# A change to a kernel

A Trainium2 kernel in raw Bass. Each change is traced through the code before it is run; then its result is given, and at the end why.

## The inputs

From the reference program:

~~~python
D_MODEL = 1024
BATCH = 1
SEQ = 512
DEPTH = 2
DEC_BATCH = 8
DEC_SEQ = 8
PAST_LEN = 2048
PAGE_SIZE = 128
N_A_LAYERS = DEPTH // 2
N_B_LAYERS = DEPTH - N_A_LAYERS
SSM_GROUP = 16
SSM_GROUPS = D_MODEL // SSM_GROUP
SSM_STATE = 64
N_HEADS = 8
HEAD_DK = 64
HEAD_DV = 2 * HEAD_DK
D_FF = -(-(-(-8 * D_MODEL // 3)) // 256) * 256
Q_BLOCK = 128
EPS = 1e-6
DT_MIN = 1e-3
DT_MAX = 1e-1
ATTN_SCALE = HEAD_DK ** -0.5
F32 = jnp.float32
kernel_name = 'yoco_s5_diffattn_adaln_step'
~~~

The reference program's inputs, by name, type and shape:

~~~text
x_prompt: float32 [1, 512, 1024]
x_sample: float32 [8, 8, 1024]
state_ssm_re: float32 [1, 8, 64, 64]
state_ssm_im: float32 [1, 8, 64, 64]
cache_k: float32 [160, 128, 8, 2, 64]
cache_v: float32 [160, 128, 8, 128]
page_table: int32 [8, 16]
c_prompt: float32 [1, 1024]
c_sample: float32 [8, 1024]
norm_mix: float32 [2, 1024]
w_ada_mix: float32 [2, 1024, 3072]
b_ada_mix: float32 [2, 3072]
norm_ffn: float32 [2, 1024]
w_ada_ffn: float32 [2, 1024, 3072]
b_ada_ffn: float32 [2, 3072]
ffn_w13: float32 [2, 1024, 5632]
ffn_w2: float32 [2, 2816, 1024]
ssm_lam_re: float32 [1, 64, 64]
ssm_lam_im: float32 [1, 64, 64]
ssm_log_step: float32 [1, 64]
ssm_b_re: float32 [1, 64, 64, 16]
ssm_b_im: float32 [1, 64, 64, 16]
ssm_c_re: float32 [1, 64, 16, 64]
ssm_c_im: float32 [1, 64, 16, 64]
ssm_d: float32 [1, 1024]
ssm_w_glu: float32 [1, 1024, 2048]
norm_kv: float32 [1024]
w_ada_kv: float32 [1024, 2048]
b_ada_kv: float32 [2048]
w_kv: float32 [1024, 2048]
k_norm: float32 [2, 64]
w_q: float32 [1, 1024, 1024]
q_norm: float32 [1, 2, 64]
diff_lambda: float32 [1, 4, 64]
subln: float32 [1, 128]
w_o: float32 [1, 1024, 1024]
~~~

## The kernel

This version passes the check below. Parts that the changes do not touch are left out, as marked.

~~~python
from contextlib import ExitStack
import math
import concourse.bass as bass
from concourse import mybir
ALU = mybir.AluOpType
ACT = mybir.ActivationFunctionType
F32 = mybir.dt.float32
F32R = mybir.dt.float32r
I32 = mybir.dt.int32
AX_X = mybir.AxisListType.X
ds = bass.ds
P = 128
# ... lines 13 to 18 left out
class Steps:
    def __init__(self, eng, sem):
        self.eng, self.sem, self.start, self.k = eng, sem, 0, 0
    def __call__(self, ins):
        ins.then_inc(self.sem, 1)
        self.k += 1
        self.eng.wait_ge(self.sem, self.start + self.k)
# ... lines 26 to 40 left out
def yoco_step(nc, a, out):
    SEQ, D = a["x_prompt"].shape[1:]
    DB, DS = a["x_sample"].shape[:2]
    G, N, PP = a["ssm_b_re"].shape[1:]
# ... lines 45 to 48 left out
    T = SEQ + DB * DS
    HALF = T // 2
    KD = D // P
    FT = DFF // P
    CH = DS
    NCH = T // CH
    PCH = SEQ // CH
    J = G // 2
    TAU = CH + 1
    C9 = 1 + DB
    SCALE = DK ** -0.5
    LAM_INIT = 0.8 - 0.6 * math.exp(-0.3 * 1)
    QB = SEQ // P
    LAG = 2
    NBUF = LAG + 1
# ... lines 64 to 71 stand in the diff
    USES, seen = {}, [0, 0]
    for name, n in PLAN:
        USES[name] = tuple(seen)
        seen[0] += H * (QB + 1) if n is None else (n + 1) // 2
        seen[1] += H * QB if n is None else n // 2
    COUNT = {"ada0": 24, "ada1": 24, "ada2": 16, "ada3": 24, "ada4": 24, "glu": 16, "up0": 2 * FT,
             "down0": 4 * KD, "kv": 16, "q": 8, "wo": 8, "up1": 2 * FT, "down1": 4 * KD}
# ... lines 79 to 100 left out
    x = keep("x", [P, KD, T])
    raw = keep("raw", [P, 4, 8, P])
    vec = keep("vec", [P, 3 * P])
    cond = keep("cond", [P, KD, 32])
    add4 = keep("add4", [P, C9])
    mod = keep("mod", [P, 5, 24, C9])
    gain = keep("gain", [P, 5, KD, C9])
    t1 = keep("t1", [P, 2, T])
# ... lines 109 to 111 left out
    sqt = keep("sqt", [P, HALF])
    ident = keep("ident", [P, P])
    ones = keep("ones", [P, P])
# ... lines 115 to 118 left out
    mark = keep("mark", [P, 12])
# ... lines 120 to 122 left out
    KB = 1024
# ... lines 124 to 127 left out
    vmat = wh[:, 0:2 * CH * J * PP].rearrange("p (r j s q) -> p r j s q", r=2, j=J, s=CH)
# ... lines 129 to 139 left out
    xtok = share("xtok", [P, 2, D], o + 6 * KB)
# ... lines 141 to 149 left out
    bbar = share("bbar", [P, 2, J, PP], o + 4 * KB)
# ... lines 151 to 154 left out
    pw = share("pw", [P, TAU, 2, J], o)
# ... lines 156 to 159 left out
    tA = share("tA", [P, J * PP], o + 9 * KB)
    tB = share("tB", [P, J * PP], o + 11 * KB)
# ... lines 162 to 200 left out
    ps = nc.alloc_psum_tensor("ps", [P, 8, BANK], F32)
    u_scr = nc.dram_tensor("u_scr", [D, CH, NCH], F32, kind="Internal").ap()
    y_scr = nc.dram_tensor("y_scr", [D, CH, NCH], F32, kind="Internal").ap()
    k_scr = nc.dram_tensor("k_scr", [PP, G, P], F32, kind="Internal").ap()
    with ExitStack() as ctx:
        def sem(name):
            return ctx.enter_context(nc.semaphore(name))
        full = [sem(f"full{s}") for s in range(2)]
        free = [sem(f"free{s}") for s in range(2)]
        raw_full = [sem(f"raw_full{s}") for s in range(4)]
        raw_done = [sem(f"raw_done{s}") for s in range(4)]
        in_small, in_x, in_b = sem("in_small"), [sem("in_x0"), sem("in_x1")], sem("in_b")
        dve_step, act_step, pool_step = sem("dve_step"), sem("act_step"), sem("pool_step")
        consts, v3_built = sem("consts"), sem("v3_built")
        x_ready, sq_ready, root_ready = sem("x_ready"), sem("sq_ready"), sem("root_ready")
        cond_ready, dt_ready, sincos_in, sincos_out = sem("cond_ready"), sem("dt_ready"), sem("sincos_in"), sem("sincos_out")
        mod_ready, bbar_ready, cpow_ready, v_ready = sem("mod_ready"), sem("bbar_ready"), sem("cpow_ready"), sem("v_ready")
        t1_ready, t2_sample, t2_ready, h_high, h_ready = sem("t1_ready"), sem("t2_sample"), sem("t2_ready"), sem("h_high"), sem("h_ready")
        t2_prompt = sem("t2_prompt")
        u_got, kmat_zero, kmat_got = sem("u_got"), sem("kmat_zero"), sem("kmat_got")
        u_put, k_put = [sem("u_put0"), sem("u_put1")], [sem("k_put0"), sem("k_put1")]
        y_put, y_got, hs_ready, hfin_ready = [sem("y_put0"), sem("y_put1")], [sem("y_got0"), sem("y_got1")], sem("hs_ready"), sem("hfin_ready")
        hout_ready, yu_ready = sem("hout_ready"), sem("yu_ready")
        slab_high, slab_read = sem("slab_high"), sem("slab_read")
        e_ready, g_high, g_ready, rows_ready = sem("e_ready"), sem("g_high"), sem("g_ready"), sem("rows_ready")
        sq_head, root_head, head_ready = sem("sq_head"), sem("root_head"), sem("head_ready")
        tok_ready, tok_put, vtok_ready = sem("tok_ready"), [sem("tok_put0"), sem("tok_put1")], sem("vtok_ready")
        head_in, s_max, e_done, w_done, wt_done, pv_out = sem("head_in"), sem("s_max"), sem("e_done"), sem("w_done"), sem("wt_done"), sem("pv_out")
        k_full, v_full = [sem(f"k_full{s}") for s in range(4)], [sem(f"v_full{s}") for s in range(4)]
        k_turned, kt_ready, scored, s_copied, v_used, w_ready, w_turned, wt_copied, o_copied, o_turned = sem("k_turned"), sem("kt_ready"), sem("scored"), sem("s_copied"), sem("v_used"), sem("w_ready"), sem("w_turned"), sem("wt_copied"), sem("o_copied"), sem("o_turned")
        kn_ready, vn_full, new_scored, m_ready, m_turned, d_ready, m_spread, s_low, e_full, l_ready, l_spread, l_read, vn_used, o_ready = (
# ... lines 232 to 238 stand in the diff
            eng.wait_ge(full[s], uses(phase, s, i) + 1)
        def wait_set(phase, s, i=0):
            n = uses(phase, s, i)
            if not (isinstance(n, int) and n == 0):
                nc.tensor.wait_ge(free[s], n)
        def halves(t):
            return t.rearrange("p (a b) -> p a b", a=2)
        dtok = [a["x_prompt"][0, i * P:(i + 1) * P, :] for i in range(QB)] + [
            a["x_sample"].rearrange("b t d -> (b t) d")]
        NTOK = [P] * QB + [DB * DS]
        def slab_source(name):
            kp = "(k p) n -> p k n"
            w = {"ada0": a["w_ada_mix"][0], "ada1": a["w_ada_ffn"][0], "ada2": a["w_ada_kv"],
                 "ada3": a["w_ada_mix"][1], "ada4": a["w_ada_ffn"][1], "glu": a["ssm_w_glu"][0],
# ... lines 253 to 257 left out
        def _(sp):
            def small(dst, src):
                sp.dma_start(dst, src).then_inc(in_small, 16)
            rows = "l (k p) -> (l k) p"
            small(v1[0:8, :], a["c_prompt"].rearrange(rows, p=P))
            small(v1[8:72, :], a["c_sample"].rearrange(rows, p=P))
            small(v1[72:88, :], a["norm_mix"].rearrange(rows, p=P))
            small(v1[88:104, :], a["norm_ffn"].rearrange(rows, p=P))
            small(v1[104:112, :], a["norm_kv"].rearrange("(k p) -> k p", p=P))
            small(v1[112:120, :], a["ssm_d"].rearrange(rows, p=P))
            small(v1[120:121, :], a["k_norm"].rearrange("(o m) d -> o (m d)", o=1))
            small(v1[121:122, :], a["q_norm"].rearrange("o m d -> o (m d)"))
            small(v1[122:123, :], a["subln"])
            small(v2[0:48, :], a["b_ada_mix"].rearrange(rows, p=P))
            small(v2[48:96, :], a["b_ada_ffn"].rearrange(rows, p=P))
            small(v2[96:112, :], a["b_ada_kv"].rearrange("(k p) -> k p", p=P))
            small(v3[0:32, :], a["ssm_lam_re"][0].rearrange("(j g) n -> j (g n)", g=2))
            small(v3[32:64, :], a["ssm_lam_im"][0].rearrange("(j g) n -> j (g n)", g=2))
            small(lst[64:96, :], a["ssm_log_step"][0].rearrange("(j g) -> j g", g=2))
            for r, name in enumerate(("state_ssm_re", "state_ssm_im")):
                for k in range(2):
                    small(hraw[:, r, k, :], a[name][0, 4 * k:4 * k + 4].rearrange("b (j g) n -> (b j) (g n)", g=2))
            small(lrow[:, :, :].rearrange("p k d -> p (k d)"), a["diff_lambda"].rearrange("o k d -> o (k d)").to_broadcast([P, 4 * DK]))
            small(pages[:, :], a["page_table"].rearrange("(o b) p -> o (b p)", o=1))
            sp.dma_start(xtok[:, 0, :], dtok[0]).then_inc(in_x[0], 16)
            sp.dma_start(xtok[:, 1, :], dtok[1]).then_inc(in_x[1], 16)
# ... lines 284 to 321 left out
            for layer in range(2):
# ... lines 323 to 329 left out
                for s in range(2):
                    sp.wait_ge(free[s], USES["ohead"][s])
# ... lines 332 to 348 left out
        def _(pe):
            mm = nc.tensor.matmul
# ... lines 351 to 364 left out
            last.then_inc(full[0], 1)
            for i in range(QB + 1):
                s = i % 2
                wait_set("x", s, i // 2)
                pe.wait_ge(in_x[s], 16 * (i // 2 + 1))
                for k in range(KD):
                    last = turn(ps[:, 4 * s + k // 4, (k % 4) * P:(k % 4) * P + NTOK[i]],
                                xtok[0:NTOK[i], s, k * P:(k + 1) * P], NTOK[i])
                last.then_inc(full[s], 1)
            def ada(n):
                name = f"ada{n}"
                pe.wait_ge(cond_ready, 2)
                with pe.Fori(0, COUNT[name] // 8) as i:
                    for s in range(2):
                        unit = i * 2 + (SLABS[name] // 4 + s)
                        wait_set(name, s, i)
                        for j in range(4):
                            pe.wait_ge(raw_full[j], (unit + 1) * 16)
                            for k in range(KD):
                                g = k % 4
                                last = mm(ps[32 * g:32 * g + 32, 4 * s, j * P:(j + 1) * P], cond[:, k, :], raw[:, j, k, :],
                                          start=(k < 4), stop=(k >= 4))
                            last.then_inc(raw_done[j], 1)
                        pe.wait_ge(rows_ready, unit + 1)
                        for j in range(4):
                            last = mm(ps[:, 4 * s + 1, j * C9:(j + 1) * C9], t2[:, s, j * P:(j + 1) * P], add4[:, :],
                                      start=True, stop=True)
                        last.then_inc(full[s], 1)
# ... lines 393 to 399 stand in the diff
            def dense(name, ready=None):
                units, slabs, per = DENSE[name]
                n0, S = SLABS[name], len(slabs)
                g0 = n0 - SLABS["glu"]
                src = gr if name.startswith("down") else hr
                kfirst = {"glu": 0, "up0": 8, "kv": 16, "q": 24, "wo": 32, "up1": 40}.get(name)
                with pe.Fori(0, units // per) as i:
                    for u in range(per):
                        s = u % 2
                        wait_set(name, s, i * (per // 2) + u // 2)
                        for j, (tile, k0, nk) in enumerate(slabs):
# ... lines 411 to 413 left out
                            for k in range(nk):
# ... lines 415 to 418 left out
                                for w, v in ((0, 0), (0, 1), (1, 0)):
                                    for h in range(2):
                                        first = k0 + k == 0 and (w, v) == (0, 0)
                                        end = j == S - 1 or slabs[j + 1][0] != tile
                                        last = mm(ps[:, 4 * s + 2 * tile + h, 0:HALF], ws[:, wslot, w, k, :],
# ... lines 424 to 431 stand in the diff
                s = u % 2
                wait_set("ssm_k", s, u // 2)
                for i in range(4):
                    g2, jj = i // 2, i % 2
                    q = slice(g2 * N, (g2 + 1) * N)
                    for r in range(2):
                        for t in range(4):
                            j = u * 8 + jj * 4 + t
# ... lines 440 to 446 stand in the diff
                for jj in range(8):
                    for r in range(2):
                        i = jj * 2 + r
# ... lines 450 to 458 stand in the diff
                wait_set("ssm_w", s, u // 2)
                for jj in range(8):
                    j = u * 8 + jj
                    for r in range(2):
                        for g2 in range(2):
                            at = (jj % 2) * 2 * NCH + r * NCH
# ... lines 465 to 472 stand in the diff
                s = u % 2
                wait_set("ssm_y", s, u // 2)
                for i in range(16):
                    g2, jj = i // 8, i % 8
# ... lines 477 to 479 left out
                    mm(dst, kmat[:, 2 * j + g2, :], uch[:, 2 * j + g2, :], start=True, stop=False)
                    for r in range(2):
                        last = mm(dst, cpow[q, j, r, 1:TAU, :].rearrange("p t q -> p (t q)"), hs[q, 0:NCH, r, j],
                                  start=False, stop=(r == 1))
                last.then_inc(full[s], 1)
            wait_set("ssm_h", 0)
            pe.wait_ge(hfin_ready, 1)
            for r in range(2):
                turn(ps[0:J, r, 0:P], hs[:, NCH, r, :], P)
# ... lines 489 to 494 stand in the diff
            dense("up0")
            dense("down0")
            norm(2)
            dense("kv")
            dense("q")
            def heads(name, m, n0):
                with pe.Fori(0, H // 2) as i:
                    for s in range(2):
                        wait_set(name, s, i)
                        pe.wait_ge(sq_head, n0 + s + 1 + 2 * i)
                        for h in range(2):
                            last = mm(ps[:, 4 * s + h, 0:HALF], m[:, :], t1[:, s, h * HALF:(h + 1) * HALF],
                                      start=True, stop=True)
                        last.then_inc(full[s], 1)
            pe.wait_ge(blocks_ready, 1)
            heads("khead", blockd, 0)
            heads("qhead", blockd, 8)
            for n, (name, src) in enumerate((("ktok", kT), ("vtok", vTf))):
                if n == 0:
                    pe.wait_ge(head_ready, 8)
                for i in range(QB + 1):
                    s = i % 2
                    wait_set(name, s, i // 2)
                    for h in range(H):
                        last = turn(ps[0:NTOK[i], 4 * s + h // 4, (h % 4) * P:(h % 4 + 1) * P],
                                    src[:, h, i * P:i * P + NTOK[i]])
                    last.then_inc(full[s], 1)
            with pe.Fori(0, H) as h:
                pe.wait_ge(head_in, h + 1)
                for i in range(QB):
                    w = (i + 1) * P
                    wait_set("attn", 0, h * (QB + 1) + i)
                    for m in range(2):
                        q = slice(m * DK, (m + 1) * DK)
                        last = mm(ps[:, m, 0:w], qh[q, i * P:w], kh[q, 0:w], start=True, stop=True)
                    last.then_inc(full[0], 1)
                    wait_set("attn", 1, h * QB + i)
                    pe.wait_ge(w_done, h * QB + i + 1)
                    for k in range(i + 1):
                        last = turn(ps[:, 4, k * P:(k + 1) * P], e01[:, 0, k * P:(k + 1) * P])
                    last.then_inc(full[1], 1)
                wait_set("attn", 0, h * (QB + 1) + QB)
                wait_set("attn", 1, h * QB + QB)
                for k in range(QB):
                    last = mm(ps[:, 0, k * P:SEQ], vh[:, k, :], wtT[:, k, k * P:SEQ], start=(k == 0), stop=(k == QB - 1))
                last.then_inc(full[0], 1)
            for s in range(2):
                pe.wait_ge(free[s], USES["ohead"][s])
# ... lines 543 to 651 left out
            pe.wait_ge(x_ready, 4 * KD)
            for i in range(QB + 1):
                s = i % 2
                wait_set("y", s, i // 2)
                for k in range(KD):
                    last = turn(ps[0:NTOK[i], 4 * s + k // 4, (k % 4) * P:(k % 4 + 1) * P],
                                x[:, k, i * P:i * P + NTOK[i]])
                last.then_inc(full[s], 1)
# ... lines 660 to 665 left out
        def cols(n, part, k, lo, hi):
            return mod[:, n, ds(part * KD + k, 1), lo:hi].rearrange("p a c -> p (a c)")
        def by_token(v):
            return v.unsqueeze(2).to_broadcast([P, DB, DS])
# ... lines 670 to 682 left out
        def _(act):
            A = nc.scalar.activation
            step = Steps(act, act_step)
            for r, name in enumerate(("ssm_c_re", "ssm_c_im")):
                for g in range(2):
                    for k in range(4):
                        act.dma_start(craw[:, r, k, g * N:(g + 1) * N],
                                      a[name][0, 16 * k:16 * k + 16].rearrange("(j g) p n -> g j p n", g=2)[g]
# ... lines 691 to 699 stand in the diff
            A(cond[:, :, 0:C9].rearrange("p k c -> p c k"), vec[:, 0:C9 * KD].rearrange("p (c k) -> p c k", c=C9), ACT.Silu
              ).then_inc(cond_ready, 1)
            A(tiny[:, 0], vec[:, 320:352], ACT.Exp).then_inc(sincos_out, 1)
            act.wait_ge(dt_ready, 2)
            A(neglam[:, :], lsum[:, 0:1], ACT.Exp)
            A(lsum[:, 2:3], lsum[:, 1:2], ACT.Exp).then_inc(sincos_out, 1)
            act.wait_ge(sincos_in, 1)
            A(tiny[:, 6], tiny[:, 1], ACT.Exp)
            A(tiny[:, 7], tiny[:, 4], ACT.Sin)
            A(tiny[:, 8], tiny[:, 5], ACT.Sin).then_inc(sincos_out, 1)
            def ada_out(n):
                with act.Fori(0, COUNT[f"ada{n}"] // 8) as i:
                    for s in range(2):
                        act.wait_ge(raw_done[3], i * 2 + (SLABS[f"ada{n}"] // 4 + s + 1))
                        A(t2[:, s, 0:BANK], ps[:, 4 * s, :], ACT.Copy).then_inc(rows_ready, 1)
                        wait_unit(act, f"ada{n}", s, i)
                        A(mod[:, n].rearrange("p m c -> p (m c)")[:, ds(i * (8 * C9) + s * (4 * C9), 4 * C9)],
                          ps[:, 4 * s + 1, 0:4 * C9], ACT.Copy).then_inc(free[s], 1)
            def root(n):
                wait_unit(act, f"norm{n}", 0)
                A(halves(rstd[:, :]), ps[:, 0:2, 0:HALF], ACT.Sqrt, bias=eps[:, 0:1], scale=1.0 / D).then_inc(free[0], 1)
            def apply(name):
                _, m, h0_ = APPLY[name]
                b0 = KD * ORDER.index(name)
                act.wait_ge(mod_ready, m + 1)
                with act.Fori(0, KD // 2) as i:
                    for s in range(2):
                        k = i * 2 + s
                        act.wait_ge(t1_ready, b0 + s + 1 + i * 2)
                        A(t2[:, s, 0:SEQ], t1[:, s, 0:SEQ], ACT.Identity, bias=cols(m, 0, k, 0, 1),
                          scale=gain[:, m, ds(k, 1), 0:1].rearrange("p a c -> p (a c)")).then_inc(t2_prompt, 1)
# ... lines 731 to 738 stand in the diff
                act.wait_ge(t1_ready, k + 1)
                if k >= 2:
                    act.wait_ge(u_put[s], 16 * (k // 2))
                A(chunks_prompt(t2[:, s, :]), t1[:, s, 0:SEQ].rearrange("p (c s) -> p c s", s=CH), ACT.Identity,
# ... lines 743 to 746 left out
            for s in range(2):
                act.wait_ge(u_put[s], 16 * (KD // 2))
            for s in range(CH):
                act.dma_start(uch[s * PP:(s + 1) * PP, :, :], u_scr.rearrange("(g p) s c -> s p g c", p=PP)[s]
                              ).then_inc(u_got, 16)
            for u in range(4):
                s = u % 2
                wait_unit(act, "ssm_k", s, u // 2)
                if u >= 2:
                    act.wait_ge(k_put[s], 16)
                for t in range(4):
                    done = A(krow[:, s].rearrange("p (j t g) m -> p t g j m", t=4, g=2)[:, t],
                             ps[32 * t:32 * t + PP, 4 * s:4 * s + 2, 0:2 * P].rearrange("p g (j m) -> p g j m", m=P), ACT.Copy)
                done.then_inc(free[s], 1)
                act.wait_ge(free[s], uses("ssm_k", s, u // 2) + 1)
                act.dma_start(k_scr[:, 16 * u:16 * u + 16, :], krow[:, s, :, :]).then_inc(k_put[s], 16)
            for s in range(2):
                act.wait_ge(k_put[s], 16 * 2)
            for u in range(4):
                s = u % 2
# ... lines 767 to 773 stand in the diff
                for r in range(2):
                    done = A(drive[:, :, r, 8 * u:8 * u + 8].rearrange("p c (b j) -> p b j c", j=2),
                             ps[:, 4 * s:4 * s + 4, 0:4 * NCH].rearrange("p b (j r c) -> p r b j c", j=2, r=2)[:, r], ACT.Copy)
                done.then_inc(free[s], 1)
# ... lines 778 to 785 stand in the diff
                for t in range(CH):
                    act.dma_start(y_scr.rearrange("(g p) t c -> t p g c", p=PP)[t, :, 16 * u:16 * u + 16, :],
                                  ysb[t * PP:(t + 1) * PP, s, :].rearrange("p (g c) -> p g c", c=NCH)).then_inc(y_put[s], 16)
            wait_unit(act, "ssm_h", 0)
            for r in range(2):
                A(hout[0:J, 3 * r, :], ps[0:J, r, 0:P], ACT.Copy)
                done = A(hout[:, 3 * r + 1:3 * r + 3, :].rearrange("p k m -> p (k m)"), ps[:, r, P:3 * P], ACT.Copy)
            done.then_inc(free[0], 1)
            act.wait_ge(free[0], uses("ssm_h", 0) + 1)
            for r in range(2):
                act.dma_start(out[2 + r][0, 0].rearrange("(j g) n -> j (g n)", g=2), hout[0:J, 3 * r, :]).then_inc(put, 16)
# ... lines 797 to 802 stand in the diff
            def split(m, late=0, nk=8):
                slot, w = m % 4, m % 2
                act.wait_ge(raw_full[slot], 16 * ((DENSE0 + m) // 4 + 1) + late * 4)
                A(ws[:, w, 0, 0:nk, :].rearrange("p k n -> p (k n)"), raw[:, slot, 0:nk, :].rearrange("p k n -> p (k n)"),
                  ACT.Copy).then_inc(slab_high, 1)
# ... lines 808 to 817 left out
            for k in range(KD):
# ... lines 819 to 822 left out
                if k + 2 < KD:
                    yu_load(k + 2)
                A(t2[:, s, 0:SEQ].rearrange("p (c s) -> p c s", s=CH), chunks_prompt(t1[:, s, :]), ACT.Gelu_apprx_tanh)
                step(A(t2[:, s, SEQ:T].rearrange("p (c s) -> p c s", s=CH), chunks_sample(t1[:, s, :]), ACT.Gelu_apprx_tanh))
                A(hr[:, k, 0, :], t2[:, s, :], ACT.Copy).then_inc(h_high, 1)
            def dense(name, tail=True):
                units, slabs, per = DENSE[name]
                S, n0 = len(slabs), SLABS[name] - DENSE0
                def turn(i, last):
                    for u in range(per):
# ... lines 833 to 842 left out
                        if name == "glu":
                            A(halves(t1[:, s, :]), ps[:, 4 * s + 2:4 * s + 4, 0:HALF], ACT.Sigmoid).then_inc(e_ready, 1)
                        elif name.startswith("up"):
                            f = i * 2 + u
                            A(halves(t1[:, s, :]), ps[:, 4 * s:4 * s + 2, 0:HALF], ACT.Silu).then_inc(e_ready, 1)
                            act.wait_ge(free[s], uses(name, s, at) + 1)
                            A(part(gr, f, 0), t2[:, s, :], ACT.Copy).then_inc(g_high, 1)
                        elif name in ("kv", "q"):
                            A(by_halves(kvT if name == "kv" else qT, i * per + u), ps[:, 4 * s:4 * s + 2, 0:HALF], ACT.Copy).then_inc(free[s], 1)
# ... lines 852 to 868 left out
            def heads(name, src, n0):
                with act.Fori(0, H // 2) as i:
                    for s in range(2):
                        A(t1[:, s, :], tile(src, i * 2 + s), ACT.Square).then_inc(sq_head, 1)
# ... lines 873 to 877 left out
            for s in range(2):
                act.wait_ge(free[s], USES["khead"][s])
            heads("khead", kT, 0)
            heads("qhead", qT, 8)
            for n, name in enumerate(("ktok", "vtok")):
                for i in range(QB + 1):
# ... lines 884 to 891 left out
                    A(dst, ps[0:NTOK[i], 4 * s:4 * s + 2, :].rearrange("p b c -> p (b c)"), ACT.Copy).then_inc(free[s], 1)
# ... lines 893 to 898 left out
            with act.Fori(0, H) as h:
                for i in range(QB):
                    w = (i + 1) * P
                    act.wait_ge(s_max, h * QB + i + 1)
# ... lines 903 to 906 left out
                wait_unit(act, "attn", 0, h * (QB + 1) + QB)
                A(oT[:, ds(h, 1), 0:SEQ].rearrange("p a t -> p (a t)"), ps[:, 0, :], ACT.Copy).then_inc(free[0], 1)
            def page(b, par, u):
                for half in range(2):
# ... lines 911 to 914 left out
                    A(kTs[:, u % 2, half], ps[:, ((par * PAGES + u) * 2 + half) % 3, :], ACT.Copy).then_inc(kt_ready, 1)
            def weights(b, par):
                act.wait_ge(m_ready, b)
                q = sc[:, (par - 1) % NBUF]
                A(q, q, ACT.Exp, bias=mq[:, 1, 0:1], scale=SCALE, accum_out=mq[:, 1, 1:2]).then_inc(e_full, 1)
# ... lines 920 to 936 left out
            with act.Fori(0, H) as i:
                A(part(hr, i, 0), tile(oT, i), ACT.Copy).then_inc(h_high, 1)
            dense("wo")
            root(3)
# ... lines 941 to 943 left out
            for i in range(QB + 1):
# ... lines 945 to 948 left out
                A(tok[0:NTOK[i], s, :], ps[0:NTOK[i], 4 * s:4 * s + 2, :].rearrange("p b c -> p (b c)"), ACT.Copy
                  ).then_inc(free[s], 1)
                act.wait_ge(free[s], uses("y", s, i // 2) + 1)
                act.dma_start(out[0][0, i * P:(i + 1) * P] if i < QB else out[1].rearrange("b t d -> (b t) d"),
                              tok[0:NTOK[i], s, :]).then_inc(tok_put[s], 16)
        @block.gpsimd
        def _(pool):
            TT = nc.gpsimd.tensor_tensor
            step = Steps(pool, pool_step)
            nc.gpsimd.memset(ones[:, :], 1.0).then_inc(consts, 1)
# ... lines 959 to 962 left out
            pool.wait_ge(consts, 3)
            quarter = ident[:, :].rearrange("p (g c) -> p g c", c=32)[:, :, 0:C9]
            step(TT(add4[:, :], quarter[:, 0], quarter[:, 1], ALU.add))
            for g in (2, 3):
# ... lines 967 to 984 stand in the diff
                        step(TT(sqs[:, q], sqs[:, q], sqt[:, :], ALU.add))
                nc.gpsimd.memset(mark[:, n:n + 1], 0.0).then_inc(sq_ready, 1)
            def cmul_pool(o_re, o_im, a_re, a_im, b_re, b_im, u, v):
                TT(u, a_re, b_re, ALU.mult)
                step(TT(v, a_im, b_im, ALU.mult))
                step(TT(o_re, u, v, ALU.subtract))
# ... lines 991 to 1000 stand in the diff
            def modulation(n):
                c = COUNT[f"ada{n}"]
                for s in range(2):
                    pool.wait_ge(free[s], USES[f"ada{n}"][s] + c // 8)
                step(TT(mod[:, n, 0:c], mod[:, n, 0:c], vec[:, BIAS[n]:BIAS[n] + c].unsqueeze(2).to_broadcast([P, c, C9]), ALU.add))
                g = vec[:, NORM[n]:NORM[n] + KD].unsqueeze(2).to_broadcast([P, KD, C9])
                step(TT(gain[:, n], mod[:, n, KD:2 * KD], g, ALU.mult))
                TT(gain[:, n], gain[:, n], g, ALU.add).then_inc(mod_ready, 1)
                pool.wait_ge(mod_ready, n + 1)
            def sample_part(s, m, k, b0, at, dst):
# ... lines 1011 to 1013 left out
                step(TT(sample(t1[:, s, :]), sample(t1[:, s, :]), g, ALU.mult))
                TT(dst, sample(t1[:, s, :]), sh, ALU.add).then_inc(t2_sample, 1)
            def apply(name):
                _, m, _h = APPLY[name]
                b0 = KD * ORDER.index(name)
                with step.loop(0, KD // 2, 2) as i:
                    for s in range(2):
                        sample_part(s, m, i * 2 + s, b0, b0 + s + 1 + i * 2, sample(t2[:, s, :]))
            modulation(0)
            for k in range(KD):
                if k >= 2:
                    pool.wait_ge(u_put[k % 2], 16 * (k // 2))
                sample_part(k % 2, 0, k, 0, k + 1, chunks_sample(t2[:, k % 2, :]))
            modulation(1)
            for s in range(2):
                wait_unit(pool, "ssm_w", s, 1)
            nc.gpsimd.memset(vk[:, :], 0.0).then_inc(kmat_zero, 1)
            modulation(2)
            modulation(3)
            modulation(4)
            squares(1)
            apply("up0")
            squares(2)
            apply("kv")
            step(nc.gpsimd.memset(blockd[:, :], 0.0))
# ... lines 1039 to 1042 left out
            nc.gpsimd.affine_select(out=masks, in_=masks, compare_op=ALU.is_ge, fill=MASKED, base=0,
                                    pattern=[[0, P // CH], [1, CH]], channel_multiplier=-1).then_inc(blocks_ready, 1)
# ... lines 1045 to 1049 left out
            for s in range(2):
                pool.wait_ge(free[s], USES["attn"][s])
            with pool.Fori(0, H) as h:
                pool.wait_ge(free[0], USES["attn"][0] + h * (QB + 1))
# ... lines 1054 to 1056 left out
            for s in range(2):
                pool.wait_ge(free[s], USES["ohead"][s])
                pool.wait_ge(tok_put[s], 16 * (6, 4)[s])
            nc.gpsimd.memset(mark[:, 9:10], 0.0).then_inc(v_used, 4)
# ... lines 1061 to 1063 left out
            TT(sign[:, 1:2], ones[:, 0:1], neglam[:, :], ALU.subtract).then_inc(sinit, 1)
# ... lines 1065 to 1084 left out
            squares(3)
            apply("up1")
        @block.vector
        def _(dve):
            TT, TS, STT = nc.vector.tensor_tensor, nc.vector.tensor_scalar, nc.vector.scalar_tensor_tensor
            CP, RED, REC = nc.vector.tensor_copy, nc.vector.tensor_reduce, nc.vector.reciprocal
            step = Steps(dve, dve_step)
            dve.wait_ge(in_small, 16 * SMALL)
            CP(v3[64:96, :].rearrange("p (g n) -> p g n", g=2), lst[64:96, :].unsqueeze(2).to_broadcast([32, 2, N])
               ).then_inc(v3_built, 1)
            for k in range(2):
                step(TT(ltmp[:, k, :], lrow[:, 2 * k, :], lrow[:, 2 * k + 1, :], ALU.mult))
            RED(lsum[:, 0:2], ltmp[:, :, :], AX_X, ALU.add)
            wait_unit(dve, "small", 0)
            CP(vec[:, 0:123], ps[:, 0, 0:123])
            CP(vec[:, P:P + 112], ps[:, 0, P:P + 112])
# ... lines 1101 to 1111 stand in the diff
            TT(T_(1), lr, T_(0), ALU.mult)
            step(TT(T_(2), li, T_(0), ALU.mult))
            step(TS(T_(3), T_(2), 1 / (2 * math.pi), ROUND, ALU.mult, ALU.add))
            step(TS(T_(3), T_(3), -ROUND, None, ALU.add))
# ... lines 1116 to 1126 left out
            nc.vector.memset(pw[:, 0, 0, :], 1.0)
            nc.vector.memset(pw[:, 0, 1, :], 0.0)
            TT(pw[:, 1, 0, :], T_(6), T_(8), ALU.mult)
            step(TT(pw[:, 1, 1, :], T_(6), T_(7), ALU.mult))
            def cmul(o_re, o_im, a_re, a_im, b_re, b_im, u, v):
                TT(u, a_re, b_re, ALU.mult)
                step(TT(v, a_im, b_im, ALU.mult))
                step(TT(o_re, u, v, ALU.subtract))
                TT(u, a_re, b_im, ALU.mult)
                step(TT(v, a_im, b_re, ALU.mult))
                step(TT(o_im, u, v, ALU.add))
            for k in (1, 2, 4):
                u, v = (t[:, 0:k * J].rearrange("p (k j) -> p k j", j=J) for t in (tA, tB))
                a_ = [pw[:, k, r].unsqueeze(1).to_broadcast([P, k, J]) for r in range(2)]
                cmul(pw[:, k + 1:2 * k + 1, 0], pw[:, k + 1:2 * k + 1, 1], a_[0], a_[1], pw[:, 1:k + 1, 0], pw[:, 1:k + 1, 1], u, v)
            TS(pws[:, 1], pw[:, CH, 1], -1.0, None, ALU.mult)
            step(CP(pws[:, 0], pw[:, CH, 1]))
            ni = pw[:, 1, 1, :]
            TS(T_(9), pw[:, 1, 0, :], -1.0, None, ALU.add)
# ... lines 1146 to 1158 left out
            u, v = (t[:, :].rearrange("p (j q) -> p j q", q=PP) for t in (tA, tB))
            f = [T_(11 + r).unsqueeze(2).to_broadcast([P, J, PP]) for r in range(2)]
            cmul(bbar[:, 0], bbar[:, 1], f[0], f[1], bmat[:, 0], bmat[:, 1], u, v)
            nc.vector.memset(mark[:, 5:6], 0.0).then_inc(bbar_ready, 1)
            with step.loop(0, TAU, 4) as t:
                p_ = [pw[:, ds(t, 1), r].rearrange("p a j -> p (a j)").unsqueeze(2).to_broadcast([P, J, PP]) for r in range(2)]
                o_ = [cpow[:, :, r, ds(t, 1), :].rearrange("p j a q -> p j (a q)") for r in range(2)]
                TT(u, p_[0], cT[:, 0], ALU.mult)
                step(TT(v, p_[1], cT[:, 1], ALU.mult))
                step(TT(o_[0], u, v, ALU.subtract))
                TT(u, p_[0], cT[:, 1], ALU.mult)
                step(TT(v, p_[1], cT[:, 0], ALU.mult))
                step(STT(o_[1], u, -1.0, v, ALU.mult, ALU.subtract))
            nc.vector.memset(mark[:, 6:7], 0.0).then_inc(cpow_ready, 1)
            def root(n):
                dve.wait_ge(free[0], USES[f"norm{n}"][0] + 1)
                step(REC(rstd[:, :], rstd[:, :]))
            root(0)
            for k in range(KD):
                if k >= 2:
# ... lines 1179 to 1191 stand in the diff
            with step.loop(0, PCH // UN, 3 * UN) as i:
                for k in range(UN):
                    c = DB + k + i * UN
                    h_ = hs[:, ds(c, 1)].rearrange("p a r j -> p (a r) j")
# ... lines 1196 to 1200 left out
            nc.vector.memset(mark[:, 7:8], 0.0).then_inc(hs_ready, 1)
            u, v = (t[:, :].rearrange("p (b r j) -> p b r j", b=DB, r=2) for t in (tA, tB))
            step(TT(u, hs[:, 0:DB], pw[:, CH, 0, :].unsqueeze(1).unsqueeze(1).to_broadcast([P, DB, 2, J]), ALU.mult))
            step(TT(v[:, :, ::-1, :], hs[:, 0:DB], pws[:, :, :].unsqueeze(1).to_broadcast([P, DB, 2, J]), ALU.mult))
            step(TT(u, u, v, ALU.add))
            TT(hfin[:, :].rearrange("p r b j -> p b r j"), u, drive[:, 0:DB], ALU.add).then_inc(hfin_ready, 1)
            for n in range(4):
                s = n % 2
                wait_unit(dve, "ssm_y", s, n // 2)
                if n >= 2:
                    dve.wait_ge(y_put[s], 16 * CH)
                for g in range(2):
                    done = CP(ysb[:, s, :].rearrange("p (j g c) -> p g j c", g=2, c=NCH)[:, g].rearrange("p (b j) c -> p b j c", b=2),
# ... lines 1214 to 1226 left out
            for k in range(KD + 1):
                if k < KD:
# ... lines 1229 to 1233 left out
                    STT(t1[:, s, :], f(uin), vec[:, 112 + k:113 + k], f(yin), ALU.mult, ALU.add).then_inc(yu_ready, 1)
                if k:
                    low(k - 1, (k - 1) % 2, k)
            def apply(name):
                _, m, hb = APPLY[name]
                with dve.Fori(0, KD // 2) as i:
                    for s in range(2):
                        TT(t1[:, s, :], tile(x, i * 2 + s), rstd[:, :], ALU.mult).then_inc(t1_ready, 1)
                    for s in range(2):
                        low(i * 2 + s, s, hb + s + 1 + i * 2)
            def dense(name, tail=True):
# ... lines 1245 to 1247 left out
                def turn(i, last):
                    for u in range(per):
# ... lines 1250 to 1284 left out
                        TT(xk[:, SEQ:T], xk[:, SEQ:T], t2[:, s, SEQ:T], ALU.add).then_inc(x_ready, 1)
# ... lines 1286 to 1309 left out
            with step.loop(0, H, QB * 5) as h:
                for i in range(QB):
                    w = (i + 1) * P
                    wait_unit(dve, "attn", 0, h * (QB + 1) + i)
# ... lines 1314 to 1318 left out
                    dve.wait_ge(free[0], uses("attn", 0, h * (QB + 1) + i) + 1)
# ... lines 1320 to 1323 left out
                    wait_unit(dve, "attn", 1, h * QB + i)
                    CP(wtT[:, 0:i + 1, i * P:w], ps[:, 4, 0:w].rearrange("p (k q) -> p k q", q=P)).then_inc(free[1], 1)
# ... lines 1326 to 1330 left out
            for s in range(2):
                dve.wait_ge(free[s], USES["ohead"][s])
            nc.vector.memset(ps[:, 6, 0:2 * DV], 0.0).then_inc(o_copied, 1)
            nc.vector.memset(mark[:, 10:11], 0.0).then_inc(wt_copied, 1)
            nc.vector.memset(mark[:, 11:12], 0.0).then_inc(o_ready, 1)
            def scores(b, par, q):
                dst = sc[:, par % NBUF, q * BANK:(q + 1) * BANK]
                dve.wait_ge(scored, b * PAGES + 4 * q + 4)
                CP(dst, ps[:, 4 + q % 2, :]).then_inc(s_copied, 1)
# ... lines 1340 to 1357 left out
            def weights(b, q):
                dve.wait_ge(w_turned, (b - LAG) * 5 + q + 1)
                if q == 4:
                    CP(wn[:, :], ps[0:CH, 7, 0:P]).then_inc(wt_copied, 1)
                    return
                dve.wait_ge(v_used, (b - LAG) * PAGES + 4 * q)
                CP(wT[:, q % 2, :], ps[:, 7, :]).then_inc(wt_copied, 1)
            def outputs(b):
                dve.wait_ge(vn_used, b - LAG + 1)
                CP(osb[:, :], ps[:, 6, 0:2 * DV]).then_inc(o_copied, 1)
# ... lines 1368 to 1395 left out
            with dve.Fori(0, H) as k:
                dve.wait_ge(h_high, 4 * KD + 1 + k)
# ... lines 1398 to 1427 left out
~~~

## The check

Each version is built for the chip and then run in the instruction-level simulator with its race detector on. The run must end, and the outputs must be finite and agree with the reference within bounds. A version can fail by a data race, a semaphore race, a deadlock, NaN or inf, wrong values, a read of memory that it has not written, or a refusal by the build. The simulator fills memory that was never written with NaN and refuses most reads of bytes that still belong to an earlier tile.

## Change 1, to the kernel above

~~~diff
--- before.py
+++ after.py
@@ -64,8 +64,8 @@
     HQ = 2 * CH
     assert D == 1024 and 2 * DK == P and DV == P and CH * PP == P and 2 * N == P and H == KD
     assert a["cache_k"].shape[1] == P and PAGES == 16 and SEQ == BANK and (DB - LAG) % NBUF == 0
-    PLAN = [("small", 1), ("x", 5), ("ada0", 6), ("norm0", 1), ("ssm_k", 4), ("ssm_v", 4), ("ada1", 6),
-            ("ssm_w", 4), ("ada2", 4), ("ada3", 6), ("ssm_y", 4), ("ssm_h", 1), ("ada4", 6),
+    PLAN = [("small", 1), ("x", 5), ("norm0", 1), ("ada0", 6), ("ssm_k", 4), ("ssm_v", 4), ("ssm_w", 4),
+            ("ada1", 6), ("ada2", 4), ("ssm_y", 4), ("ssm_h", 1), ("ada3", 6), ("ada4", 6),
             ("glu", 8), ("norm1", 1), ("up0", 22), ("down0", 8), ("norm2", 1), ("kv", 16), ("q", 8),
             ("khead", 8), ("qhead", 8), ("ktok", 5), ("vtok", 5), ("attn", None),
             ("ohead", 8), ("wo", 8), ("norm3", 1), ("up1", 22), ("down1", 8), ("y", 5)]
@@ -232,7 +232,7 @@
             sem("kn_ready"), sem("vn_full"), sem("new_scored"), sem("m_ready"), sem("m_turned"), sem("d_ready"), sem("m_spread"),
             sem("s_low"), sem("e_full"), sem("l_ready"), sem("l_spread"), sem("l_read"), sem("vn_used"), sem("o_ready"))
         qbd_ready, sinit, put, vput, in_pages = sem("qbd_ready"), sem("sinit"), sem("put"), sem("vput"), sem("in_pages")
-        blocks_ready = sem("blocks_ready")
+        blocks_ready, square_ready, square_used = sem("blocks_ready"), sem("square_ready"), sem("square_used")
         def uses(phase, s, i=0):
             return USES[phase][s] + i
         def wait_unit(eng, phase, s, i=0):
@@ -393,7 +393,7 @@
             def norm(n):
                 name = f"norm{n}"
                 wait_set(name, 0)
-                pe.wait_ge(sq_ready, n + 1)
+                pe.wait_ge(sq_ready, n)
                 for h in range(2):
                     last = mm(ps[:, h, 0:HALF], ones[:, :], halves(sqs[:, :])[:, h, :], start=True, stop=True)
                 last.then_inc(full[0], 1)
@@ -424,8 +424,13 @@
                                                   src[:, k0 + k, v, h * HALF:(h + 1) * HALF], start=first,
                                                   stop=(end and k == nk - 1 and (w, v) == (1, 0)))
                             last.then_inc(full[s] if j == S - 1 else slab_read, 1)
+            wait_set("norm0", 0)
+            for k in range(KD):
+                pe.wait_ge(square_ready, k + 1)
+                for h in range(2):
+                    last = mm(ps[:, h, 0:HALF], ones[:, :], t1[:, k % 2, h * HALF:(h + 1) * HALF], start=(k == 0), stop=(k == KD - 1))
+                last.then_inc(square_used if k < KD - 1 else full[0], 1)
             ada(0)
-            norm(0)
             pe.wait_ge(bbar_ready, 1)
             pe.wait_ge(cpow_ready, 1)
             for u in range(4):
@@ -440,7 +445,7 @@
                             last = mm(ps[32 * t:32 * t + PP, 4 * s + g2, jj * P:(jj + 1) * P], bbar[q, r, j, :],
                                       cpow[q, j, r, 0:CH, :].rearrange("p t q -> p (t q)"), start=(r == 0), stop=(r == 1))
                 last.then_inc(full[s], 1)
-            pe.wait_ge(v_ready, 1)
+            pe.wait_ge(v_ready, 2)
             for u in range(4):
                 s = u % 2
                 wait_set("ssm_v", s, u // 2)
@@ -450,9 +455,8 @@
                         last = turn(ps[:, 4 * s + i // 4, (i % 4) * P:(i % 4 + 1) * P],
                                     vmat[:, r, u * 8 + jj].rearrange("p s q -> p (s q)"))
                 last.then_inc(full[s], 1)
-            ada(1)
             for s in range(2):
-                pe.wait_ge(free[s], USES["ada1"][s])
+                pe.wait_ge(free[s], USES["ssm_w"][s])
             pe.wait_ge(u_got, 16 * CH)
             for u in range(4):
                 s = u % 2
@@ -465,8 +469,8 @@
                             last = mm(ps[g2 * N:(g2 + 1) * N, 4 * s + jj // 2, at:at + NCH],
                                       vT[:, j, r, g2 * N:(g2 + 1) * N], uch[:, 2 * j + g2, :], start=True, stop=True)
                 last.then_inc(full[s], 1)
+            ada(1)
             ada(2)
-            ada(3)
             pe.wait_ge(kmat_got, 16 * CH)
             pe.wait_ge(hs_ready, 1)
             for u in range(4):
@@ -489,6 +493,7 @@
                 for k in range(2):
                     last = turn(ps[:, r, (k + 1) * P:(k + 2) * P], hfin[:, r, 4 * k:4 * k + 4, :].rearrange("p b j -> p (b j)"))
             last.then_inc(full[0], 1)
+            ada(3)
             ada(4)
             dense("glu")
             norm(1)
@@ -691,9 +696,6 @@
                                       ).then_inc(in_b, 16)
             for r, name in enumerate(("ssm_b_re", "ssm_b_im")):
                 act.dma_start(bmat[:, r], a[name][0].rearrange("(j g) n p -> (g n) j p", g=2)).then_inc(in_b, 16)
-            for i in range(2, QB + 1):
-                wait_unit(act, "x", i % 2, i // 2 - 1)
-                act.dma_start(xtok[0:NTOK[i], i % 2, :], dtok[i]).then_inc(in_x[i % 2], 16)
             wait_unit(act, "small", 0)
             act.wait_ge(dt_ready, 1)
             act.wait_ge(cond_ready, 1)
@@ -731,8 +733,21 @@
                         act.wait_ge(t2_prompt, b0 + s + 1 + i * 2)
                         act.wait_ge(t2_sample, b0 + s + 1 + i * 2)
                         A(part(hr, k, 0), t2[:, s, :], ACT.Copy).then_inc(h_high, 1)
+            for i in range(QB + 1):
+                s = i % 2
+                wait_unit(act, "x", s, i // 2)
+                if i + 2 <= QB:
+                    act.dma_start(xtok[0:NTOK[i + 2], s, :], dtok[i + 2]).then_inc(in_x[s], 16)
+                A(x[:, :, i * P:i * P + NTOK[i]].rearrange("p (b k) t -> p b k t", b=2),
+                  ps[:, 4 * s:4 * s + 2, :].rearrange("p b (k t) -> p b k t", t=P)[:, :, :, 0:NTOK[i]], ACT.Copy).then_inc(free[s], 1)
+            for s in range(2):
+                act.wait_ge(free[s], USES["norm0"][s])
+            for k in range(KD):
+                if k >= 2:
+                    act.wait_ge(square_used, k - 1)
+                A(t1[:, k % 2, :], x[:, k, :], ACT.Square).then_inc(square_ready, 1)
+            root(0)
             ada_out(0)
-            root(0)
             act.wait_ge(mod_ready, 1)
             for k in range(KD):
                 s = k % 2
@@ -767,7 +782,6 @@
                 wait_unit(act, "ssm_v", s, u // 2)
                 A(vT[:, 8 * u:8 * u + 8].rearrange("p j r m -> p (j r m)"),
                   ps[:, 4 * s:4 * s + 4, :].rearrange("p b c -> p (b c)"), ACT.Copy).then_inc(free[s], 1)
-            ada_out(1)
             for u in range(4):
                 s = u % 2
                 wait_unit(act, "ssm_w", s, u // 2)
@@ -778,8 +792,8 @@
             act.wait_ge(kmat_zero, 1)
             for s in range(CH):
                 act.dma_start(kmat[s * PP:(s + 1) * PP, :, s * PP:P], k_scr[:, :, 0:P - s * PP]).then_inc(kmat_got, 16)
+            ada_out(1)
             ada_out(2)
-            ada_out(3)
             for u in range(4):
                 s = u % 2
                 act.wait_ge(free[s], uses("ssm_y", s, u // 2) + 1)
@@ -797,6 +811,7 @@
                 for k in range(2):
                     act.dma_start(out[4 + r][0, 4 * k:4 * k + 4].rearrange("b (j g) n -> (b j) (g n)", g=2),
                                   hout[:, 3 * r + 1 + k, :]).then_inc(put, 16)
+            ada_out(3)
             ada_out(4)
             for s in range(2):
                 act.wait_ge(y_put[s], 16 * 2 * CH)
@@ -967,18 +982,13 @@
                 step(TT(add4[:, :], add4[:, :], quarter[:, g], ALU.add))
             nc.gpsimd.memset(cond[:, :, :].rearrange("p k c -> p (k c)"), 0.0).then_inc(cond_ready, 1)
             def squares(n):
-                if n == 0:
-                    for s in range(2):
-                        pool.wait_ge(free[s], USES["ada0"][s])
-                else:
-                    pool.wait_ge(x_ready, KD * (n - 1) + 1)
+                pool.wait_ge(x_ready, KD * (n - 1) + 1)
                 for h in range(2):
                     q = slice(h * HALF, (h + 1) * HALF)
                     done = TT(sqs[:, q], x[:, 0, q], x[:, 0, q], ALU.mult)
                 step(done)
                 with step.loop(1, KD - 1, 4) as k:
-                    if n:
-                        pool.wait_ge(x_ready, KD * (n - 1) + 1 + k)
+                    pool.wait_ge(x_ready, KD * (n - 1) + 1 + k)
                     for h in range(2):
                         q = slice(h * HALF, (h + 1) * HALF)
                         step(TT(sqt[:, :], tile(x, k)[:, q], tile(x, k)[:, q], ALU.mult))
@@ -991,10 +1001,9 @@
                 TT(u, a_re, b_im, ALU.mult)
                 step(TT(v, a_im, b_re, ALU.mult))
                 step(TT(o_im, u, v, ALU.add))
-            squares(0)
             pool.wait_ge(bbar_ready, 1)
             u_, v_ = (t[:, :].rearrange("p (j q) -> p j q", q=PP) for t in (pA, pB))
-            for s in range(CH):
+            for s in range(CH // 2):
                 p_ = [pw[:, CH - 1 - s, r].unsqueeze(2).to_broadcast([P, J, PP]) for r in range(2)]
                 cmul_pool(vmat[:, 0, :, s, :], vmat[:, 1, :, s, :], p_[0], p_[1], bbar[:, 0], bbar[:, 1], u_, v_)
             nc.gpsimd.memset(mark[:, 4:5], 0.0).then_inc(v_ready, 1)
@@ -1101,11 +1110,6 @@
             CP(vec[:, 2 * P:2 * P + 96], ps[:, 0, 2 * P:2 * P + 96]).then_inc(dt_ready, 1)
             CP(h0[:, :, :].rearrange("p r b -> p (r b)"), ps[:, 1, :]).then_inc(dt_ready, 1)
             CP(cT[:, :, :, :].rearrange("p r j q -> p r (j q)"), ps[:, 2:4, :]).then_inc(free[0], 1)
-            for i in range(QB + 1):
-                s = i % 2
-                wait_unit(dve, "x", s, i // 2)
-                CP(x[:, :, i * P:i * P + NTOK[i]].rearrange("p (b k) t -> p b k t", b=2),
-                   ps[:, 4 * s:4 * s + 2, :].rearrange("p b (k t) -> p b k t", t=P)[:, :, :, 0:NTOK[i]]).then_inc(free[s], 1)
             lr, li = vec[:, 256:288], vec[:, 288:320]
             T_ = lambda n: tiny[:, n, :]
             dve.wait_ge(sincos_out, 1)
@@ -1179,13 +1183,18 @@
                     dve.wait_ge(t2_prompt, k - 1)
                     dve.wait_ge(t2_sample, k - 1)
                 TT(t1[:, k % 2, :], x[:, k, :], rstd[:, :], ALU.mult).then_inc(t1_ready, 1)
+            u, v = (t[:, :].rearrange("p (j q) -> p j q", q=PP) for t in (tA, tB))
+            for s in range(CH // 2, CH):
+                p_ = [pw[:, CH - 1 - s, r].unsqueeze(2).to_broadcast([P, J, PP]) for r in range(2)]
+                cmul(vmat[:, 0, :, s, :], vmat[:, 1, :, s, :], p_[0], p_[1], bbar[:, 0], bbar[:, 1], u, v)
+            nc.vector.memset(mark[:, 0:1], 0.0).then_inc(v_ready, 1)
             for s in range(2):
-                dve.wait_ge(free[s], USES["ada1"][s])
+                dve.wait_ge(free[s], USES["ssm_w"][s])
             for r in range(2):
                 CP(hs[:, 0:DB, r, :], h0[:, r, :].rearrange("p (b j) -> p b j", b=DB))
             step(nc.vector.memset(hs[:, DB], 0.0))
             for s in range(2):
-                dve.wait_ge(free[s], USES["ada2"][s])
+                dve.wait_ge(free[s], USES["ada1"][s])
             u, v = (t[:, 0:2 * J].rearrange("p (r j) -> p r j", r=2) for t in (tA, tB))
             a8 = pw[:, CH, 0, :].unsqueeze(1).to_broadcast([P, 2, J])
             UN = 4
~~~

### Trace

**Step 1. The hunks, in order.**
- PLAN: `norm0` moves before `ada0`, `ssm_w` before `ada1`, and `ada3` after `ssm_h`. This shifts USES, the thresholds for `full` and `free`.
- New semaphores `square_ready` and `square_used`.
- PE `norm(n)` waits `sq_ready` n instead of n + 1.
- PE: norm0 becomes eight accumulated pairs of matmuls over `t1`, in banks 0 and 1, before `ada(0)`.
- PE: `v_ready` threshold goes from 1 to 2.
- PE: `ada(1)` moves after ssm_w, `ada(3)` after ssm_h, and the wait before ssm_w uses USES["ssm_w"].
- ACT: the early `xtok` loads are removed. A new loop loads `xtok`, copies x out of PSUM, squares into `t1`, then runs `root(0)`.
- ACT: `ada_out(1)` moves after the kmat DMAs and `ada_out(3)` after the ssm_h outputs.
- Pool: `squares(0)` is removed and the vmat loop covers s = 0..3 only.
- DVE: the x copies are removed, vmat s = 4..7 is added, and two `free` thresholds change.

**Step 2. The USES numbers.** Slot 0 takes (n+1)//2 and slot 1 takes n//2. Starts as (slot 0, slot 1): small (0,0), x (1,0), norm0 (4,2), ada0 (5,2), ssm_k (8,5), ssm_v (10,7), ssm_w (12,9), ada1 (14,11), ada2 (17,14), ssm_y (19,16), ssm_h (21,18), ada3 (22,18), ada4 (25,21). PE issues norm0, ada0, ssm_k, ssm_v, ssm_w, ada1, ada2, ssm_y, ssm_h, ada3, ada4. The orders agree, so the threshold arithmetic holds on PE.

**Step 3. The x units.** PE unit i = 0 needs `free[0]` >= 1, which `CP(cT...).then_inc(free[0], 1)` gives, and `in_x[0]` >= 16 from SP. ACT waits `full[0]` >= 2, loads tile 2 into slot 0, and copies banks 0 and 1. Tile 4 is loaded after unit 2, and `in_x[0]` reaches 48 as `16 * (i // 2 + 1)` asks. The reload follows PE's reads through `full[s]`. ACT may read PSUM and write fp32 SBUF. At the end `free` is (4,2), exactly the norm0 start.

**Step 4. The squares.** k = 0 and k = 1 write `t1` slots 0 and 1. At k = 2 ACT waits `square_used` >= 1, raised by PE's k = 0 pair. At k = 7 it waits for 6, raised by k = 5, the last reader of slot 1. PE increments `square_used` seven times and `full[0]` once. Could the two accumulation groups clear each other's bits? Each h has its own bank, and the Trainium skill's PSUM page limits the clearing of a first matmul to one bank, so no. ACT's `root(0)` waits for `full[0]` >= 5. DVE's later `t1` writes wait `free[0]` >= 5, so they follow it. PE's wait on `consts` for `ones` would be in lines left out.

**Step 5. sq_ready.** The first Pool call left is `squares(1)`, giving `sq_ready` 1, and `norm(1)` waits 1. `mark[:, 0:1]` loses its Pool writer and gains a DVE writer. Consistent.

**Step 6. v_ready.** Pool adds one after s = 0..3 and DVE adds one after s = 4..7. The value 2 needs both, so neither increment alone can meet the wait. DVE's half comes after its `t1` loop, whose waits on `t2_prompt` and `t2_sample` are fed by ACT and Pool after `modulation(0)`. `modulation(0)` needs `free` (8,5), supplied by `ada_out(0)`. No cycle here.

**Step 7. What ordered tA and xtok?** `xtok` is at `o + 6 * KB`, 2 × 1024 × 4 bytes = 8 KiB, so o+6K to o+14K. `tA` is at `o + 9 * KB` and `tB` at `o + 11 * KB`, 2 KiB each. `bbar` starts at `o + 4 * KB` and is 4 KiB. If `o` holds one value throughout, all three overlap `xtok`. The removed DVE loop waited for every x unit on `full` before writing them. Now DVE passes to the powers of `pw` with only `sincos_out` printed, and ACT raises its last `sincos_out` before its x loop. That would leave the `tA` writes unordered against the token loads and PE's reads. Lines 141 to 149 and 1116 to 1126 are left out; they could rebind `o` or hold a wait. This is a possible race, not one proven by print.

**Step 8. The moved `ada_out(1)` on ACT.** The new ACT order after ssm_w is:
- `act.wait_ge(kmat_zero, 1)`
- eight kmat DMAs
- `ada_out(1)`, then `ada_out(2)`

Who raises `kmat_zero`? Pool, with `nc.gpsimd.memset(vk[:, :], 0.0).then_inc(kmat_zero, 1)`. Pool's unchanged order is `modulation(0)`, the sample parts, `modulation(1)`, the waits on ssm_w, then that memset.

`modulation(1)` starts with `pool.wait_ge(free[s], USES[f"ada{n}"][s] + c // 8)`. With c = 24 that is `free[0]` >= 17 and `free[1]` >= 14.

**Step 9. Can anything else raise free that far?** After the four ssm_w units ACT has brought `free` to (14,11). The next three increments on each slot are ada1's, and their only source is `ada_out(1)`: `A(mod[:, n]...).then_inc(free[s], 1)` on ACT. Later units also depend on it: PE's `ada(1)` waits for `rows_ready`, which `ada_out` raises, so PE stops in its first ada1 unit. DVE's new wait is `free` >= (14,11), which is met, but DVE frees nothing before the ssm_y units, which PE cannot issue.

So ACT holds at `kmat_zero` >= 1, Pool holds at `free[0]` >= 17, and PE holds at `rows_ready`. ACT issues in program order and a wait blocks what follows. In the earlier code `ada_out(1)` stood before ssm_w on ACT, ahead of the `kmat_zero` wait, so Pool could pass. The move closes the cycle ACT → Pool → ACT on every schedule.

**Step 10. The remaining moves.** `ada_out(3)` after ssm_h matches PE's order. Pool's `modulation(2)` and `modulation(3)` come after `kmat_zero`, and nothing printed for ssm_y or ssm_h waits on them. They add no second cycle.

**Step 11. Weighing.** The cycle in steps 8 and 9 rests wholly on printed lines and is certain: `kmat_zero` needs `modulation(1)`, which needs `ada_out(1)`, which stands behind the wait on `kmat_zero`. The overlap in step 7 would be met earlier if `o` is unchanged, but it depends on lines left out, so it ranks second. The forecast is that the run stops with ACT, Pool and PE waiting on each other.

Verdict before the run: it deadlocks (chance of passing: 3 in 100).

### Result

The version deadlocked.

~~~text
DeadlockException: Deadlock detected!
simulate(): machine quiescent with 25 timeline(s) still parked — deadlock:
  Core 0: PL waits for ACT, ACT waits for PL.
  The program has branches, so an instruction said to be still to come may never run.
  Core 0: PL is stuck at I-10901 (EventSemaphore, just before kernel.py:1014): free0 (Sem102) is 14 and must be >= 17. ACT I-8775 (Activation, kernel.py:718) would add 1, but comes 14 instructions after I-8745, where ACT is stuck; 40 more instructions would add to it.
  Core 0: ACT is stuck at I-8745 (DMACopy, kern
~~~

## Trying a fix

Steps 8 and 9 found this: PL at `free0` 14, needing 17, is `modulation(1)`; ACT I-8775 is the `mod` copy behind the `kmat_zero` wait, likely at DMACopy I-8745. The `kmat_zero` memset must precede `modulation(1)` on Pool; reordering there keeps ACT's new order.

~~~diff
--- before.py
+++ after.py
@@ -1034,8 +1034,8 @@
                     pool.wait_ge(u_put[k % 2], 16 * (k // 2))
                 sample_part(k % 2, 0, k, 0, k + 1, chunks_sample(t2[:, k % 2, :]))
-            modulation(1)
             for s in range(2):
                 wait_unit(pool, "ssm_w", s, 1)
             nc.gpsimd.memset(vk[:, :], 0.0).then_inc(kmat_zero, 1)
+            modulation(1)
             modulation(2)
             modulation(3)
~~~

Pool now needs only the ssm_w units before the memset, and those need nothing from `ada_out(1)`. ACT then passes its DMAs and frees ada1 to 17 and 14, which `modulation(1)` awaits. The order of `mod_ready` increments is unchanged, and the memset keeps its waits. The remaining risk is the overlap of `xtok` with `tA`, `tB` and `bbar` from step 7, which rests on left-out lines. Chance of passing: 64 in 100.

The patched version passed the check.

The pass confirms that the cycle through `kmat_zero` is gone; it does not explain step 7's overlap, and the patched version was not run on a chip. The patch cures the fault and gives up no part of the change. The first try's "must precede `modulation(1)` on Pool" holds only if ACT's order is kept: ACT's `kmat_zero` wait and kmat DMAs could instead follow `ada_out(1)`, a placement that no run tested.

## Why change 1 failed

The deciding rule comes from the code: an engine's wait holds back its later instructions, and neither the `kmat_zero` increment nor the ada1 increments of `free` have another source in time. Before the change, `ada_out(1)` stood ahead of the `kmat_zero` wait on ACT, so Pool could pass. A chip would likely hang too; the Trainium skill's page on debugging hangs names an unsatisfiable set of semaphore waits as a cause.

The trace in hindsight. The forecast was right, by the real cause. Steps 8 and 9 decided it, and they hold.

Step 7's possible race over `xtok`, `tA`, `tB` and `bbar` rested on left-out lines. The patched version leaves those lines alone and passed the race detector, so the check found no such race; whether a rebound `o` or an unseen wait explains that is not shown. Step 4's remark about `consts` also rested on unseen lines. Step 10's claim of no second cycle agrees with the pass.

To carry over. When a block that raises a semaphore is moved later on one engine, past a wait on another engine's signal, check whether that other engine must first see the moved block's increments before it can give that signal.
